# A change to a kernel

A Trainium2 kernel in Tile. Each change is traced through the code before it is run; then its result is given, and at the end why.

## The inputs

From the reference program:

~~~python
D_MODEL = 1024
BATCH = 1
SEQ = 4096
DEPTH = 1
CHUNK = 64
Q_BLOCK = 128
EPS = 1e-6
N_HEADS_A = 8
N_KV_A = 2
HEAD_DIM = 64
ROT_DIM = HEAD_DIM // 4
ROPE_THETA = 500000.0
N_IDX_HEADS = 8
IDX_DIM = 32
IDX_ROT_DIM = IDX_DIM // 4
TOPK_MAX = 256
WIDTH_A = N_HEADS_A * HEAD_DIM
POOL_WINDOWS = (2, 4, 8, 16)
N_POOL_GROUPS = 4
POOL_GROUP_DIM = 128
WIDTH_B = N_POOL_GROUPS * POOL_GROUP_DIM
N_BRANCHES = 2
SPLIT_SIZES = (
    WIDTH_A,
    N_KV_A * HEAD_DIM,
    N_KV_A * HEAD_DIM,
    N_IDX_HEADS * IDX_DIM,
    IDX_DIM,
    N_IDX_HEADS,
    WIDTH_A,
    WIDTH_B,
    WIDTH_B,
    N_BRANCHES * D_MODEL,
)
D_IN = int(sum(SPLIT_SIZES))
SPLIT_POINTS = [int(s) for s in np.cumsum(SPLIT_SIZES)[:-1]]
kernel_name = "hybrid_dsa_pool_gated_block"
_drawn_inputs = setup_inputs
def setup_inputs(seed: int = 0) -> dict:
    key = jax.random.key(seed)
    ks = jax.random.split(key, 13)
    f32 = jnp.float32
    x = jax.random.normal(ks[0], (BATCH, SEQ, D_MODEL), f32)
    offsets = jax.random.randint(ks[1], (BATCH, 1), 0, 100000, dtype=jnp.int32)
    positions = (jnp.arange(SEQ, dtype=jnp.int32)[None, :] + offsets).astype(jnp.int32)
    norm_g = 1.0 + 0.02 * jax.random.normal(ks[2], (DEPTH, D_MODEL), f32)
    w_in = jax.random.normal(ks[3], (DEPTH, D_MODEL, D_IN), f32) * D_MODEL ** -0.5
    merge_bias = 0.02 * jax.random.normal(ks[4], (DEPTH, N_BRANCHES, D_MODEL), f32)
    q_norm_g = 1.0 + 0.02 * jax.random.normal(ks[5], (DEPTH, HEAD_DIM), f32)
    k_norm_g = 1.0 + 0.02 * jax.random.normal(ks[6], (DEPTH, HEAD_DIM), f32)
    pool_w = jax.random.normal(ks[7], (DEPTH, N_POOL_GROUPS, POOL_GROUP_DIM, POOL_GROUP_DIM), f32) * POOL_GROUP_DIM ** -0.5
    pool_scale = 1.0 + 0.1 * jax.random.normal(ks[8], (DEPTH, WIDTH_B), f32)
    w_branch_a = jax.random.normal(ks[9], (DEPTH, WIDTH_A, D_MODEL), f32) * WIDTH_A ** -0.5
    w_branch_b = jax.random.normal(ks[10], (DEPTH, WIDTH_B, D_MODEL), f32) * WIDTH_B ** -0.5
    w_out = jax.random.normal(ks[11], (DEPTH, D_MODEL, D_MODEL), f32) * D_MODEL ** -0.5
    return {"x": x, "positions": positions, "norm_g": norm_g, "w_in": w_in,
            "merge_bias": merge_bias, "q_norm_g": q_norm_g, "k_norm_g": k_norm_g,
            "pool_w": pool_w, "pool_scale": pool_scale, "w_branch_a": w_branch_a,
            "w_branch_b": w_branch_b, "w_out": w_out}
def setup_inputs(seed=0):
    import zlib
    import numpy as np
    out = dict(_drawn_inputs(seed))
    spreads = {}
    factors = {'norm_g': 5.536, 'merge_bias': 8.0, 'q_norm_g': 8.0, 'k_norm_g': 8.0}
    for name, (base, spread) in spreads.items():
        noise = np.random.default_rng([zlib.crc32(name.encode()), seed]).standard_normal(out[name].shape)
        drawn = base * np.exp(spread * noise) if base else spread * noise
        out[name] = __import__('jax').numpy.asarray(drawn.astype(out[name].dtype))
    for name, factor in factors.items():
        out[name] = (out[name] * factor).astype(out[name].dtype)
    return out
~~~

## The kernel

This version passes the check below. Parts that the changes do not touch are left out, as marked.

~~~python
import math
from contextlib import ExitStack
from statistics import NormalDist
import numpy as np
import concourse.bass as bass
import concourse.tile as tile
from concourse import mybir
F32 = mybir.dt.float32
F32R = mybir.dt.float32r
BF = mybir.dt.bfloat16
I32 = mybir.dt.int32
U8 = mybir.dt.uint8
AF = mybir.ActivationFunctionType
OP = mybir.AluOpType
AX = mybir.AxisListType
PSUM = bass.MemoryType.PSUM
DRAM = bass.MemoryType.DRAM
S, D, P = 4096, 1024, 128
NB = S // P
KT = D // P
CH = 512
NCH = S // CH
EPS = 1e-6
C_Q, C_K, C_V, C_QI, C_KI, C_WI = 0, 512, 640, 768, 1024, 1056
C_ZA, C_U, C_ZB, C_GA, C_GB = 1064, 1576, 2088, 2600, 3624
NROW = 1064
INV_FREQ = [1.0, 0.1939227432012558, 0.03760603070259094, 0.007292664609849453,
            0.0014142135623842478, 0.00027424818836152554, 5.3182957344688475e-05,
            1.0313385246263351e-05,
            1.0, 0.03760603070259094, 0.0014142135623842478, 5.3182957344688475e-05]
# ... lines 31 to 36 stand in the diff
SGN = 1
WR = 2
WWAIT = 5
RL = 4
RLAG = 1
CHN = 4.0
SLK = 0.3
BKE = 2.0
BKA = 1.5
BKD = 3.0
PSS = 0.2
AHEAD = 0.03
def bc(ap, shape):
    return ap.to_broadcast(shape)
class K:
    def __init__(self, tc, a):
        self.tc, self.nc, self.a = tc, tc.nc, a
        self.es = ExitStack()
        self.cp = self.es.enter_context(tc.tile_pool(name="consts", reuse_waits="tile", bufs=1))
        self.dp = self.es.enter_context(tc.tile_pool(name="scratch", bufs=1, space=DRAM))
    def consts(self):
        nc, cp, a = self.nc, self.cp, self.a
        self.esi = ExitStack()
        ci = self.ci = self.esi.enter_context(self.tc.tile_pool(name="constsi", reuse_waits="tile", bufs=1))
        self.flag = cp.tile([P, NB], F32, name="flag")
        self.es1 = ExitStack()
        c1 = self.es1.enter_context(self.tc.tile_pool(name="consts1", reuse_waits="tile", bufs=1))
        ii = c1.tile([P, P], I32, name="ii")
        nc.gpsimd.iota(ii, pattern=[[1, P]], base=0, channel_multiplier=-1)
        self.ident = cp.tile([P, P], F32, name="ident")
        nc.vector.tensor_scalar(self.ident, ii, 0.0, None, op0=OP.is_equal)
        self.kis = ci.tile([P, S], F32R, name="kis")
        self.wi = ci.tile([P, NB, 8], F32, name="wi")
        self.qn2 = ci.tile([P, NB, 9], F32, name="qn2")
        self.cst = cp.tile([P, a["cst"].shape[1]], F32, name="cst")
# ... lines 72 to 74 left out
    def tables(self, pt):
        nc, a = self.nc, self.a
        with self.tc.tile_pool(name="prep", reuse_waits="tile", bufs=1) as sp:
            rows = sp.tile([28, P], F32, name="rows")
            nc.sync.dma_start(rows[0:8], a["norm_g"].rearrange("o (t p) -> (o t) p", p=P))
            nc.sync.dma_start(rows[8:24], a["merge_bias"].rearrange("o b (t p) -> (o b t) p", p=P))
            nc.sync.dma_start(rows[24:28], a["pool_scale"].rearrange("o (t p) -> (o t) p", p=P))
# ... lines 82 to 84 left out
            nc.sync.dma_start(gq[:, 0], bass.AP(tensor=a["q_norm_g"].tensor, offset=a["q_norm_g"].offset,
                                                ap=[[0, P], [1, 64]]))
            nc.sync.dma_start(gq[:, 1], bass.AP(tensor=a["k_norm_g"].tensor, offset=a["k_norm_g"].offset,
                                                ap=[[0, P], [1, 64]]))
            nc.sync.dma_start(self.cst, a["cst"])
            nc.vector.tensor_scalar(self.gqk[:, 0:8], bc(gq[:, 0:1], [P, 8, 64]), 0.125, None, op0=OP.mult)
            nc.vector.tensor_copy(self.gqk[:, 8:10], bc(gq[:, 1:2], [P, 2, 64]))
            pos_f = sp.tile([NB, P], F32, name="pos_f")
            nc.vector.tensor_copy(pos_f, pos_i)
            nc.tensor.transpose(pt[:, 0:28], rows, self.ident[:28, :28])
            nc.tensor.transpose(pt[:, 32:64], pos_f, self.ident[:NB, :NB])
            nc.vector.tensor_copy(self.col, pt[:, 0:28])
            pos = sp.tile([P, NB], F32, name="pos")
            nc.vector.tensor_copy(pos, pt[:, 32:64])
            sh = [P, NB, 12]
            ang = sp.tile(sh, F32, name="ang")
            nc.vector.tensor_tensor(ang, bc(pos[:, :, None], sh), bc(self.cst[:, None, 0:12], sh), op=OP.mult)
# ... lines 102 to 108 left out
            nc.vector.tensor_tensor(nl, n, nh, op=OP.subtract)
# ... lines 110 to 123 left out
    def rsqrt(self, pool, v, shape):
# ... lines 125 to 128 left out
        nc.vector.reciprocal(y, t)
# ... lines 130 to 133 left out
    def mm3(self, out, lh, ll, rh, rl, kt):
        nc = self.nc
        for k in range(kt):
            nc.tensor.matmul(out, lh(k), rh(k), start=(k == 0), stop=False)
            nc.tensor.matmul(out, lh(k), rl(k), start=False, stop=False)
            nc.tensor.matmul(out, ll(k), rh(k), start=False, stop=(k == kt - 1))
    def phase1(self):
        nc, tc, a = self.nc, self.tc, self.a
        self.rowD = self.dp.tile([S, NROW], F32, name="rowD")
# ... lines 143 to 145 left out
        with ExitStack() as es:
            sp = es.enter_context(tc.tile_pool(name="p1", reuse_waits="tile", bufs=2))
            esx = ExitStack()
            xp = esx.enter_context(tc.tile_pool(name="p1x", reuse_waits="tile", bufs=2, side="right"))
            wp = es.enter_context(tc.tile_pool(name="p1w", reuse_waits="tile", bufs=1))
            pp = es.enter_context(tc.tile_pool(name="p1ps", reuse_waits="tile", bufs=2, space=PSUM))
            X, H, M, R, W = {}, {}, {}, {}, {}
            gn = xp.tile([P, D], F32, name="gn", bufs=1)
            def ep():
                esx.close()
                self.esr = ExitStack()
                self.early = self.esr.enter_context(tc.tile_pool(name="a2e", reuse_waits="tile", bufs=2, side="right"))
# ... lines 158 to 161 left out
            def stats(t):
                rs = sp.tile([P, 1], F32, name="rs", bufs=3)
                sq = xp.tile([P, D], BF, name="sq")
                nc.scalar.activation(sq, X[t], AF.Square, accum_out=rs)
# ... lines 166 to 168 left out
            def transp(t, f):
# ... lines 170 to 172 left out
                pt = pp.tile([P, 4, P], F32, name="pt")
                for k in range(4):
                    c = (f * 4 + k) * P
                    nc.tensor.transpose(pt[:, k], X[t][:, c:c + P], self.ident)
                s = slice(f * 4, f * 4 + 4)
                nc.scalar.activation(h[:, s], pt, AF.Copy)
                nc.vector.tensor_tensor(l[:, s], pt, h[:, s].bitcast(F32), op=OP.subtract)
# ... lines 180 to 182 left out
            def project(t, key, c0=0, c1=None):
                if t not in M:
                    M[t] = (pp.tile([P, 1024], F32, name="ma"), pp.tile([P, 512], F32, name="mb"))
# ... lines 186 to 191 left out
            def evac(t):
                ma, mb = M.pop(t)
                r = sp.tile([P, NROW], F32, name="row", bufs=3)
                qk = ma[:, 0:640].rearrange("p (h d) -> p h d", d=64)
                sq = sp.tile([P, 10, 64], F32, name="sqk")
                nc.scalar.activation(sq, qk, AF.Square)
# ... lines 198 to 202 left out
                nc.vector.tensor_tensor(rq, qk, bc(ss[:, :, None], [P, 10, 64]), op=OP.mult)
                nc.scalar.activation(r[:, 640:768], ma[:, 640:768], AF.Copy)
                nc.scalar.activation(r[:, 768:NROW], mb[:, 0:296], AF.Copy)
                nc.gpsimd.tensor_tensor(rq, rq, self.gqk, op=OP.mult)
                ri = r[:, 768:1056].rearrange("p (h d) -> p h d", d=32)
                for v, h, half, o in ((rq, 10, 8, 0), (ri, 9, 4, 8)):
                    sh = [P, h, 2, half]
                    x12 = v[:, :, 0:2 * half].rearrange("p h (s e) -> p h s e", s=2)
                    mc = sp.tile(sh, F32, name=f"mc{half}")
                    ms = sp.tile(sh, F32, name=f"ms{half}")
                    cos = self.trig[:, t, None, None, o:o + half]
                    sin = self.trig[:, t, None, None, 12 + o:12 + o + half]
                    nc.gpsimd.tensor_tensor(mc, x12, bc(cos, sh), op=OP.mult)
                    nc.gpsimd.tensor_tensor(ms, x12, bc(sin, sh), op=OP.mult)
                    nc.gpsimd.tensor_tensor(x12[:, :, 0], mc[:, :, 0], ms[:, :, 1], op=OP.subtract)
                    nc.gpsimd.tensor_tensor(x12[:, :, 1], ms[:, :, 0], mc[:, :, 1], op=OP.add)
                nc.sync.dma_start(self.rowD[t * P:(t + 1) * P], r)
                R[t] = r
            def index_key(t):
                r = R.pop(t)
# ... lines 223 to 227 left out
                nc.gpsimd.tensor_copy(k4, bc(r[:, None, C_KI:C_KI + 32], [P, 4, 32]))
                pk = pp.tile([P, 4, P], F32, name="pt")
                nc.tensor.transpose(pk[:, 0], k4.rearrange("p r d -> p (r d)"), self.ident)
                ks = self.kis[:, t * P:(t + 1) * P]
                nc.scalar.activation(ks, pk[:, 0], AF.Copy)
                for p0 in (32, 96):
                    nc.vector.tensor_tensor(ks[p0:p0 + 32], pk[p0:p0 + 32, 0], ks[p0:p0 + 32].bitcast(F32),
                                            op=OP.subtract)
            def weights(key, c0, w):
# ... lines 237 to 240 left out
                for o in range(0, w, 128):
# ... lines 242 to 244 left out
                    todo.append((slice(o, e), raw[:, :, :e - o]))
                def part():
                    q, r = todo.pop(0)
                    nc.scalar.activation(hi[:, :, q], r, AF.Copy)
                    nc.vector.tensor_tensor(lo[:, :, q], r, hi[:, :, q].bitcast(F32), op=OP.subtract)
# ... lines 250 to 261 left out
            pg = pp.tile([P, 1024], F32, name="ma")
            for f in range(2):
                fs = slice(f * 512, f * 512 + 512)
                nc.tensor.matmul(pg[:, fs], one, grow[:, fs], start=True, stop=True)
            nc.scalar.activation(gn, pg, AF.Copy)
# ... lines 267 to 290 left out
            self.tables(pp.tile([P, 512], F32, name="pt"))
# ... lines 292 to 335 left out
    def split(self, pool, src, shape, name, bufs=2):
# ... lines 337 to 342 left out
    def guess(self, room, pc):
# ... lines 344 to 353 left out
        ks = take(1)
        nc.vector.tensor_reduce(ks, self.qn2[:, :, 8], axis=AX.X, op=OP.add)
        ones = take(P)
        nc.vector.memset(ones, 1.0 / (S * 32))
        nc.tensor.matmul(pc, ones, ks, start=True, stop=True)
# ... lines 359 to 375 left out
        nc.scalar.activation(sd, sd, AF.Sqrt, scale=m2)
        nc.vector.tensor_scalar(sd, sd, 1e-20, None, op0=OP.max)
        nc.vector.reciprocal(t, sd)
        for _ in range(3):
# ... lines 380 to 391 left out
    def phase_index(self):
# ... lines 393 to 398 left out
        es = ExitStack()
        sp = es.enter_context(tc.tile_pool(name="a2", reuse_waits="tile", bufs=2))
        rp = es.enter_context(tc.tile_pool(name="a2r", reuse_waits="tile", bufs=1))
        pp = es.enter_context(tc.tile_pool(name="a2ps", reuse_waits="tile", bufs=2, space=PSUM))
# ... lines 403 to 416 left out
        now = 0
        pend = []
        def later(n, f, *args):
            pend.append((now + n, f, args))
        def due():
            for x in [x for x in pend if x[0] <= now]:
                pend.remove(x)
                x[1](*x[2])
# ... lines 425 to 428 left out
        Q = {}
        def prep(b):
            q = sp.tile([P, 256], F32, name="qi")
            nc.sync.dma_start(q, self.rowD[b * P:(b + 1) * P, C_QI:C_QI + 256])
            t = sp.tile([P, 8, P], F32R, name="qT")
            yield
            q4 = [sp.tile([P, 4, 4, 32], F32, name="q4", bufs=2) for _ in range(2)]
            for f in range(2):
                nc.gpsimd.tensor_copy(q4[f], bc(q[:, f * P:(f + 1) * P].rearrange("p (h d) -> p h d", d=32)
                                                [:, :, None, :], [P, 4, 4, 32]))
                use("pool", 1.1)
            yield
            yield
            for f in range(2):
                yield
                pt = pp.tile([P, 4, P], F32, name="pt", bufs=1)
                for h in range(4):
                    nc.tensor.transpose(pt[:, h], q4[f][:, h].rearrange("p r d -> p (r d)"), self.ident)
                tp = use("pe", 0.44)
                yield
                sl = t[:, f * 4:f * 4 + 4]
                use("dve", 0.6, use("act", 0.48, tp) + 0.2)
                nc.scalar.activation(sl, pt, AF.Copy)
                v.tensor_tensor(sl[64:], pt[64:], sl[64:].bitcast(F32), op=OP.subtract)
            Q[b] = t
        def scores(b):
            L = P * (b + 1)
            acc = where[b]
            t = Q.pop(b)
            last = 8 * (-(-L // 1024))
            def piece(o, h):
                n = min(1024, L - o)
                ps = pp.tile([P, 1024], F32, name="ps")
# ... lines 462 to 464 left out
                tp = use("pe", n * 0.42e-3, ps_free[-2])
                me = len(ps_free)
                ps_free.append(tp + 1.2)
                def relu():
                    rl = sp.tile([P, 1024], F32, name="rl", bufs=RL)
# ... lines 470 to 504 left out
        def topk(g):
# ... lines 506 to 508 left out
            T = sp.tile([P, 8], F32, name="tk_t")[:, :n]
# ... lines 510 to 534 left out
            for i in range(7):
                SG = {}
                for j, b in enumerate(g):
                    L = P * (b + 1)
                    sg = SG[b] = sp.tile([P, S], mybir.dt.float8e4, name="sg", bufs=SGN)
                    for e, o in enumerate(range(0, L, EV)):
                        m = min(EV, L - o)
                        nc.scalar.activation(sg[:, o:o + m], where[b][:, o:o + m], AF.Sign, bias=T[:, j:j + 1],
                                             scale=-1.0, accum_out=s4[:, e, j:j + 1], saturate=False)
# ... lines 544 to 590 left out
        def finish(b, j, sg, T, ss):
            L = P * (b + 1)
            acc = where[b]
            n_p = -(-L // 1024)
# ... lines 595 to 600 left out
                z = sp.tile([P, 1024], F32, name="rl", bufs=RL)
# ... lines 602 to 607 left out
            sel = sp.tile([P, 4], F32, name="sel")
# ... lines 609 to 614 left out
            for p in range(n_p):
                o = p * 1024
                n = min(1024, L - o)
                bt = sp.tile([P, 1024], BF, name="bt", bufs=2)
# ... lines 619 to 636 left out
        def pool(c, g, pu, pz):
# ... lines 638 to 644 left out
            def sums():
                nc.gpsimd.tensor_copy(halo[g], u[:, w2:])
                use("pool", 0.2 + 0.62 * (g + 1))
                cur, lo, sh = u, 0, 1
                for i in range(g + 1):
                    nx = sp.tile([P, 16 + w2], F32, name=f"s{i % 2}", bufs=PB)
                    nc.gpsimd.tensor_tensor(nx[:, lo + sh:], cur[:, lo + sh:], cur[:, lo:16 + w2 - sh], op=OP.add)
                    cur, lo, sh = nx, lo + sh, sh * 2
                if c == 0:
                    nc.gpsimd.tensor_tensor(cur[:, 16:32], cur[:, 16:32], self.cst[:, 32 + 16 * g:48 + 16 * g],
                                            op=OP.mult)
                zs = sp.tile([P, w2], F32, name="zsm", bufs=3)
                v.tensor_tensor(zs, pz, sg, op=OP.mult)
                use("dve", 0.4)
                later(2, mean, cur, zs)
# ... lines 660 to 674 left out
            def mix(ph, pl, zs):
                pm = pp.tile([P, w2], F32, name="pd", bufs=3)
# ... lines 677 to 679 left out
            def scale(pm, zs):
# ... lines 681 to 724 left out
        def weight(s, m):
            def parts():
# ... lines 727 to 729 left out
                nc.scalar.activation(hi, raw, AF.Copy)
                use("act", 0.95)
                W[s, m] = (hi, lo)
                later(1, rest, raw, hi, lo)
            def rest(raw, hi, lo):
                nc.gpsimd.tensor_tensor(lo, raw, hi.bitcast(F32), op=OP.subtract)
# ... lines 736 to 738 left out
            later(1 if m < 2 else WWAIT, parts)
        def due_all():
            nonlocal now
            while pend:
                due()
                now += 1
        def load_b(pool, c):
            out = []
            for i in range(2):
                t = pool.tile([P, 4, CH], F32R, name=f"h{i}", bufs=1)
                nc.sync.dma_start(t.bitcast(F32), self.bD[i][:, :, c * CH:(c + 1) * CH].rearrange("k p n -> p k n"))
                out.append(t)
# ... lines 751 to 757 left out
        def project_b(s):
            G = []
            todo = [self.gD[8 + m, :, c * CH:(c + 1) * CH] for c in range(S // CH) for m in range(8)]
            for c in range(S // CH):
                if c + 1 < S // CH:
                    chunk(s, c + 1)
                bh, bl = H.pop((s, c))
                for m in range(8):
                    while len(G) < 3 and todo:
                        d = todo.pop(0)
                        G.append((d, sp.tile([P, CH], F32, name="sgm", bufs=SGB)))
                        nc.sync.dma_start(G[-1][1], d)
                    dst, gb = G.pop(0)
                    pd = pp.tile([P, CH], F32, name="pd", bufs=3)
                    wh, wl = (w[:, 4 * (m % 2):4 * (m % 2) + 4] for w in W[s, m // 2])
                    for k in range(4):
# ... lines 774 to 776 left out
                        if k == 1:
                            yield
# ... lines 779 to 782 left out
                    later(1, out)
                    yield
        def dense():
            for s, mine in enumerate(sweeps):
                if mine[0][0] == "y":
                    yield from project_b(s)
                    continue
                nxt = len(sweeps[s + 1]) if s + 1 < len(sweeps) else 0
                for c in range(S // w2):
                    if c + 1 < S // w2:
                        chunk(s, c + 1)
                    elif nxt:
                        chunk(s + 1, 0)
                    hh, hl = H.pop((s, c))
                    pu = None
                    for m, (kind, i) in enumerate(mine):
                        pd = pp.tile([P, w2], F32, name="pd", bufs=3)
                        wh, wl = W[s, m]
                        for k in range(KT):
# ... lines 802 to 805 left out
                            if k == 3:
                                yield
                        if kind == "u":
                            pu = pd
                        elif kind == "zb":
                            later(1, pool, c, i, pu, pd)
                        else:
                            later(1, gate, c, kind, i, pd)
                        if c == S // w2 - 1 and m < nxt:
                            weight(s + 1, m)
                        if c == S // w2 - 2 and m < 2 and nxt:
                            fetch(s + 1, m)
                        yield
        def slot(i):
            g = groups[i] if i < len(groups) else []
            q = groups[i - 1] if i > 0 else []
            L = sum(P * (b + 1) for b in g)
            n = sum(8 * -(-P * (b + 1) // 1024) for b in g)
            l = sum(P * (b + 1) for b in q)
            ve = n * 0.15 + L * 8 * 1.04e-3 + l * 3.2e-3 + (18 if q else 0) + 2 * len(q)
            sc = n * 0.05 + L * 8 * 0.834e-3 + 7 * (l * 0.834e-3 + 0.28 * evals(q)) + 1.0 * len(g)
# ... lines 827 to 832 left out
        slots = [slot(i) for i in range(len(groups) + 1)]
        total_t = sum(slots)
        di = dense()
        first = prep(order[0])
        for halves in range(8):
            now += 1
            due()
            next(di)
            next(first, None)
        self.guess(ring[:, RING - 1200:], pp.tile([P, w2], F32, name="pd", bufs=3)[:, 0:1])
        for _ in first:
            pass
        nxt = order[1:]
        ahead = iter(())
# ... lines 847 to 850 left out
        for i, t in enumerate(slots):
            chain = ahead
            ahead = topk(groups[i]) if i < len(groups) else None
            if ahead:
                next(ahead)
            wait = set(groups[i - 1]) if i > 0 else set()
            g = groups[i] if i < len(groups) else []
            total = sum(8 * (-(-P * (b + 1) // 1024)) for b in g)
            done = 0
            def walk():
                for b in g:
                    c = nxt.pop(0) if nxt else None
                    pr = prep(c) if c is not None else iter(())
                    n_s = 8 * (-(-P * (b + 1) // 1024))
                    d = 0
                    for j, _ in enumerate(scores(b)):
                        while d < 8 * (j + 1) / n_s:
                            next(pr, None)
                            d += 1
                        yield
            sc = walk()
            want = (max(rl_free), "act") if i > 0 else None
            while want or done < total:
                now += 1
                due()
                pe = clk["pe"]
                if wait <= ready:
                    while want and want[0] <= max(pe, clk[want[1]]) + SLK and clk[want[1]] <= pe + BKE:
                        want = next(chain, None)
                k = 0
                while done < total and k < 2 and ps_free[-2] <= clk["pe"] + PSS and clk["act"] <= pe + BKA and \
                        clk["dve"] <= pe + BKD and past + t * done / total <= total_t * (halves / 1024 + AHEAD):
                    done += 1
                    k += 1
                    next(sc)
                if next(di, 0) is None:
# ... lines 887 to 890 left out
            for _ in sc:
                pass
            past += t
        for _ in di:
            now += 1
            due()
        due_all()
        es.close()
        self.esr.close()
        self.phase_exact()
        self.esi.close()
    def phase_exact(self):
        nc, tc, a = self.nc, self.tc, self.a
        with ExitStack() as es:
            sp = es.enter_context(tc.tile_pool(name="x", reuse_waits="tile", bufs=1))
            pp = es.enter_context(tc.tile_pool(name="xps", reuse_waits="tile", bufs=1, space=PSUM))
            one = sp.tile([P, 1], F32, name="one")
            nc.vector.memset(one, 1.0)
            pc = pp.tile([1, NB], F32, name="pc")
            nc.tensor.matmul(pc, one, self.flag, start=True, stop=True)
            cnt = sp.tile([1, NB + 1], I32, name="cnt")
            tot = sp.tile([1, 1], F32, name="tot")
            nc.vector.tensor_reduce(tot, pc, axis=AX.X, op=OP.add)
            nc.vector.tensor_copy(cnt[:, 0:NB], pc)
            nc.vector.tensor_copy(cnt[:, NB:NB + 1], tot)
            total = nc.values_load(cnt[0:1, NB:NB + 1], min_val=0, max_val=S)
            with tc.If(total > 0):
                with tc.For_i(2, NB) as b:
                    nb = nc.values_load(cnt[0:1, bass.ds(b, 1)], min_val=0, max_val=P)
                    with tc.If(nb > 0):
                        self.exact_block(b)
    def exact_block(self, b):
        nc, tc, a = self.nc, self.tc, self.a
        v = nc.vector
        with ExitStack() as es:
            sp = es.enter_context(tc.tile_pool(name="xb", reuse_waits="tile", bufs=1))
            pp = es.enter_context(tc.tile_pool(name="xbps", reuse_waits="tile", bufs=1, space=PSUM))
            row = self.rowD.rearrange("(t p) c -> t p c", p=P)[bass.ds(b, 1)].rearrange("t p c -> (t p) c")
# ... lines 929 to 931 left out
            nc.sync.dma_start(lim, a["cst"][:, 96 + 7 * NB:96 + 8 * NB][:, bass.ds(b, 1)])
            q4 = sp.tile([P, 8, 4, 32], F32, name="q4")
            nc.gpsimd.tensor_copy(q4, bc(q[:, 0:256].rearrange("p (h d) -> p h d", d=32)[:, :, None, :], [P, 8, 4, 32]))
            t = sp.tile([P, 8, P], F32R, name="t")
            for f in range(2):
                pt = pp.tile([P, 4, P], F32, name="pt")
                for h in range(4):
                    nc.tensor.transpose(pt[:, h], q4[:, f * 4 + h].rearrange("p r d -> p (r d)"), self.ident)
                sl = t[:, f * 4:f * 4 + 4]
                nc.scalar.activation(sl, pt, AF.Copy)
                v.tensor_tensor(sl[64:], pt[64:], sl[64:].bitcast(F32), op=OP.subtract)
            acc = sp.tile([P, S], F32, name="acc")
            work = sp.tile([P, S], F32, name="work")
            for p in range(4):
# ... lines 946 to 949 left out
                v.tensor_scalar(acc[:, o:o + 1024], key, lim, -3e38, op0=OP.is_ge, op1=OP.mult)
                sm = sp.tile([P, 1024], F32, name="sm")
                for h in range(8):
                    ps = pp.tile([P, 1024], F32, name="ps", bufs=2)
                    for s in range(0, 1024, 512):
                        nc.tensor.matmul(ps[:, s:s + 512], t[:, h], self.kis[:, o + s:o + s + 512], start=True,
                                         stop=True)
                    rl = sp.tile([P, 1024], F32, name="rl", bufs=2)
                    nc.scalar.activation(rl, ps, AF.Relu)
                    w = q[:, C_WI - C_QI + h:C_WI - C_QI + h + 1]
                    if h == 0:
                        v.tensor_scalar(sm, rl, w, None, op0=OP.mult)
                    else:
                        v.scalar_tensor_tensor(sm, rl, w, sm, op0=OP.mult, op1=OP.add)
                v.tensor_tensor(acc[:, o:o + 1024], acc[:, o:o + 1024], sm, op=OP.add)
            v.tensor_copy(work, acc)
            m8 = sp.tile([P, 8], F32, name="m8")
            for _ in range(32):
                v.max(m8, work)
                v.match_replace(out=work, in_to_replace=m8, in_values=work, imm_value=-3.3e38)
            v.tensor_tensor(work, work, acc, op=OP.is_equal)
            bt = sp.tile([P, S], BF, name="bt")
            v.tensor_scalar(bt, work, -1e30, None, op0=OP.mult)
            nc.sync.dma_start(self.biasD[bass.ds(b, 1)].rearrange("t p c -> (t p) c"), bt)
    def phase_attention(self):
        nc, tc, a = self.nc, self.tc, self.a
        self.oD = self.dp.tile([4, P, S], F32, name="oD")
        es = ExitStack()
# ... lines 978 to 990 stand in the diff
                nc.gpsimd.memset(bt[0:64, L - 64:L], -1e30)
# ... lines 992 to 1114 stand in the diff
        es = ExitStack()
        sp = es.enter_context(tc.tile_pool(name="c", reuse_waits="tile", bufs=2))
        wp = es.enter_context(tc.tile_pool(name="cw", reuse_waits="tile", bufs=1))
        pp = es.enter_context(tc.tile_pool(name="cps", reuse_waits="tile", bufs=2, space=PSUM))
        v = nc.vector
        w2 = 2 * P
        A, Y = {}, {}
        def load(c):
            cs = slice(c * w2, (c + 1) * w2)
            A[c] = []
            for kk in range(4):
                o = sp.tile([P, w2], F32, name="o", bufs=3)
                nc.sync.dma_start(o, self.oD[kk, :, cs])
                z = sp.tile([P, w2], F32, name="z", bufs=3)
                nc.sync.dma_start(z, self.gD[16 + kk, :, cs])
                v.tensor_tensor(o, o, z, op=OP.mult)
                A[c].append(self.split(sp, o, [P, w2], "a", bufs=8))
        wa_h = wp.tile([P, 4, D], F32R, name="wah")
        wa_l = wp.tile([P, 4, D], F32R, name="wal")
        wo_h = wp.tile([P, KT, D], F32R, name="woh")
        wo_l = wp.tile([P, KT, D], F32R, name="wol")
        def put(h, l, k, rows):
            raw = sp.tile([P, D], F32, name="raw", bufs=4)
            for p0, r0, n, src in rows:
                nc.sync.dma_start(raw[p0:p0 + n], src[r0:r0 + n])
            nc.scalar.activation(h[:, k], raw, AF.Copy)
            v.tensor_tensor(l[:, k], raw, h[:, k].bitcast(F32), op=OP.subtract)
        def branch(c):
            cs = slice(c * w2, (c + 1) * w2)
            Y[c] = []
            for m in range(8):
# ... lines 1146 to 1149 left out
                ms = slice(m * P, (m + 1) * P)
                pa = pp.tile([P, w2], F32, name="pa", bufs=4)
# ... lines 1152 to 1155 left out
                Y[c].append(self.split(sp, ga, [P, w2], "y", bufs=17))
                yield
        def project(c):
            for t in range(2):
                rows = slice(c * w2 + t * P, c * w2 + (t + 1) * P)
                for f in range(2):
                    fs = slice(f * 512, f * 512 + 512)
                    x = sp.tile([P, 512], F32, name="x", bufs=3)
                    nc.sync.dma_start(x, a["x"][0, rows, fs])
                    po = pp.tile([P, 512], F32, name="po")
                    ts = slice(t * P, (t + 1) * P)
                    self.mm3(po, lambda k: Y[c][k][0][:, ts], lambda k: Y[c][k][1][:, ts], lambda k: wo_h[:, k, fs],
                             lambda k: wo_l[:, k, fs], KT)
                    v.tensor_tensor(x, po, x, op=OP.add)
                    nc.sync.dma_start(a["out"][0, rows, fs], x)
                    yield
        n_c = S // w2
        for kk in range(4):
            src = a["w_branch_a"][0]
            put(wa_h, wa_l, kk, [(0, kk * 64, 64, src), (64, 256 + kk * 64, 64, src)])
        load(0)
        for _ in branch(0):
            pass
        load(1)
        for k in range(KT):
            put(wo_h, wo_l, k, [(0, k * P, P, a["w_out"][0])])
        for c in range(n_c):
            b = branch(c + 1) if c + 1 < n_c else iter(())
            if c + 2 < n_c:
                load(c + 2)
            next(b, None)
            for _ in project(c):
                next(b, None)
# ... lines 1189 to 1195 stand in the diff
    for g in range(4):
        w = 2 << g
        c[:, 32 + 16 * g:48 + 16 * g] = [w / min(t + 1, w) for t in range(16)]
    nd = NormalDist()
    target = 252.5
    for b in range(2, NB):
        for half in range(2):
            n = P * b + 64 * (half + 1)
            z = nd.inv_cdf(1 - target / n)
            v = (z - 0.08, (z * z - 1) / 6, z / 3, (target / n) / nd.pdf(z), P * (b + 1) / 2 + target,
# ... lines 1206 to 1211 stand in the diff
def kernel(x, positions, norm_g, w_in, merge_bias, q_norm_g, k_norm_g, pool_w, pool_scale,
           w_branch_a, w_branch_b, w_out):
    import concourse.bacc as bacc
    from concourse.bass_utils import run_bass_kernel_spmd
    values = (x, positions, norm_g, w_in, merge_bias, q_norm_g, k_norm_g, pool_w, pool_scale,
              w_branch_a, w_branch_b, w_out)
    arrays = {n: np.ascontiguousarray(v) for n, v in zip(NAMES, values)}
    arrays["cst"] = cst_array()
    nc = bacc.Bacc("TRN2", target_bir_lowering=False, num_devices=1)
    a = {n: nc.dram_tensor(n, v.shape, mybir.dt.from_np(v.dtype), kind="ExternalInput").ap()
         for n, v in arrays.items()}
    a["out"] = nc.dram_tensor("out", x.shape, F32, kind="ExternalOutput").ap()
    with tile.TileContext(nc) as tc:
        k = K(tc, a)
        with k.es:
            k.consts()
            k.phase1()
            k.phase_index()
            k.phase_attention()
            k.phase_out()
    r = run_bass_kernel_spmd(nc, [arrays], core_ids=[0])
    return r.results[0]["out"]
~~~

## The check

Each version is built for the chip and then run in the instruction-level simulator with its race detector on. The run must end, and the outputs must be finite and agree with the reference within bounds. A version can fail by a data race, a semaphore race, a deadlock, NaN or inf, wrong values, a read of memory that it has not written, or a refusal by the build. The simulator fills memory that was never written with NaN and refuses most reads of bytes that still belong to an earlier tile. Tile gives a tile its slot at its first write; tiles of one tag take their slots in the order in which the code first writes them, while other ready work may be reordered; a deadlock over slots is found when the kernel is built. The race detector takes semaphore waits and drains, with what follows from them, as order. Queue order serves between TensorE's matmuls and transposes, except in the row-tile case below; on another engine it does not order a compute instruction's write after an earlier compute instruction's read, whatever the distance. It also counts as data races, when nothing orders them, two engines on one PSUM bank and 32-partition quadrant, reads included; two matmuls from different row tiles of one tiling mode into one bank and quadrant; and two Pool instructions in which different Q7 cores both read or both write the same 16 partitions, the cores being counted from each operand's start partition. A wait on an engine's compute instruction covers its earlier compute instructions. Most reads of SBUF or PSUM bytes last written under another tensor's name are refused, padding included.

## Change 1, to the kernel above

~~~diff
--- before.py
+++ after.py
@@ -31,6 +31,17 @@
 TWO_PI = (6.28125, 0.0019350051879882812, 3.019813448190689e-07, 1.0253376606378076e-11)
 MAGIC = 12582912.0
 LAG = 2
+SB = 3
+TB = 5
+FL = 4
+FB = 0
+FD = 4
+FE = 2
+AL = 4
+AP = 6
+AD = 10
+SPD = 1
+BTL = 5
 EV = 2048
 PB = 1
 SGB = 4
@@ -978,13 +989,35 @@
         sp = es.enter_context(tc.tile_pool(name="b", reuse_waits="tile", bufs=2))
         rp = es.enter_context(tc.tile_pool(name="br", reuse_waits="tile", bufs=1))
         pp = es.enter_context(tc.tile_pool(name="bps", reuse_waits="tile", bufs=1, space=PSUM))
-        ks = [rp.tile([P, S], F32R, name=f"ks{g}") for g in range(2)]
+        es.enter_context(tc.manual_schedule())
+        v, act, pe = nc.vector, nc.scalar, nc.tensor
+        ks = rp.tile([P, 2, S], F32R, name="ks")
+        k2 = rp.tile([P, 2, S], F32R, name="k2")
         vv = rp.tile([P, NB, 128], F32, name="vv")
-        v = nc.vector
-        Q, BI, ST = {}, {}, {}
-        def prep(b):
+        id4 = rp.tile([P, 4, P], BF, name="id4")
+        v.tensor_copy(id4, bc(self.ident[:, None, :], [P, 4, P]))
+        ones = rp.tile([P, 64], F32, name="ones")
+        v.memset(ones, 1.0)
+        sel = self.cst[:, 96 + 8 * NB:96 + 8 * NB + 4]
+        units = [(b, half) for b in range(NB) for half in range(2)]
+        flat = [(u, kt) for u, (b, _) in enumerate(units) for kt in range(b + 1)]
+        L_, Q, BI, BT, MX, T, ACC, PV = {}, {}, {}, {}, {}, {}, {}, {}
+        pend = []
+        step = 0
+        def st():
+            return pp.tile([P, 4, P], F32, name="st", bufs=SB)
+        def later(n, f, *args):
+            pend.append((step + n, f, args))
+        def due():
+            for x in [x for x in pend if x[0] <= step]:
+                pend.remove(x)
+                x[1](*x[2])
+        def load(b):
             rows = slice(b * P, (b + 1) * P)
             L = P * (b + 1)
+            qk = sp.tile([P, 640], F32, name="qk")
+            nc.sync.dma_start(qk, self.rowD[rows, 0:640])
+            nc.sync.dma_start(vv[:, b], self.rowD[rows, C_V:C_V + 128])
             bt = sp.tile([P, S], BF, name="bias")
             if b < 2:
                 nc.gpsimd.memset(bt[:, :L], 0.0)
@@ -992,123 +1025,191 @@
             else:
                 nc.sync.dma_start(bt[:, :L], self.biasD[b, :, :L])
             BI[b] = bt
-            qk = sp.tile([P, 640], F32, name="qk")
-            nc.sync.dma_start(qk, self.rowD[rows, 0:640])
-            nc.sync.dma_start(vv[:, b], self.rowD[rows, C_V:C_V + 128])
             q2 = sp.tile([P, 10, 2, 64], F32, name="q2", bufs=1)
             nc.gpsimd.tensor_copy(q2, bc(qk.rearrange("p (h d) -> p h d", d=64)[:, :, None, :], [P, 10, 2, 64]))
-            pt = pp.tile([P, 4, P], F32, name="pt", bufs=3)
+            L_[b] = q2
+        def prep(b):
+            rows = slice(b * P, (b + 1) * P)
+            q2 = L_.pop(b)
+            pt = st()
             for g in range(2):
-                nc.tensor.transpose(pt[:, g], q2[:, 8 + g].rearrange("p r d -> p (r d)"), self.ident)
-            for g in range(2):
-                kt = ks[g][:, rows]
-                nc.scalar.activation(kt, pt[:, g], AF.Copy)
-                v.tensor_tensor(kt[64:], pt[64:, g], kt[64:].bitcast(F32), op=OP.subtract)
-            qh = sp.tile([P, 8, P], F32R, name="qh")
-            ql = sp.tile([P, 8, P], F32R, name="ql")
+                pe.transpose(pt[:, g], q2[:, 8 + g].rearrange("p r d -> p (r d)"), self.ident)
+            kt = ks[:, :, rows]
+            act.activation(kt, pt[:, 0:2], AF.Copy)
+            act.activation(k2[0:64, :, rows], pt[0:64, 0:2], AF.Copy)
+            act.activation(k2[64:68, :, rows], bc(sel[64:68, 0:2][:, :, None], [4, 2, P]), AF.Copy)
+            v.tensor_tensor(kt[64:], pt[64:, 0:2], kt[64:].bitcast(F32), op=OP.subtract)
+            qh = sp.tile([P, 8, P], F32R, name="qh", bufs=3)
+            ql = sp.tile([P, 8, P], F32R, name="ql", bufs=3)
+            Q[b] = (qh, ql)
             for f in range(2):
-                pt = pp.tile([P, 4, P], F32, name="pt", bufs=3)
+                pt = st()
                 for h in range(4):
-                    nc.tensor.transpose(pt[:, h], q2[:, f * 4 + h].rearrange("p r d -> p (r d)"), self.ident)
+                    pe.transpose(pt[:, h], q2[:, f * 4 + h].rearrange("p r d -> p (r d)"), self.ident)
                 sl = slice(f * 4, f * 4 + 4)
-                nc.scalar.activation(qh[:, sl], pt, AF.Copy)
-                v.tensor_tensor(ql[:, sl], pt, qh[:, sl].bitcast(F32), op=OP.subtract)
-            Q[b] = (qh, ql)
-        def logits(b, half):
+                act.activation(qh[:, sl], pt, AF.Copy)
+                v.tensor_tensor(ql[0:64, sl], pt[0:64], qh[0:64, sl].bitcast(F32), op=OP.subtract)
+        def flip(b, k0):
+            if k0 == 0:
+                BT[b] = sp.tile([P, NB, P], BF, name="bT")
+            n = min(FL, b + 1 - k0)
+            pt = st().rearrange("p j q -> p (j q)").bitcast(BF).rearrange("p (k q) -> p k q", q=P)
+            for i in range(n):
+                pe.transpose(pt[:, i], BI[b][:, (k0 + i) * P:(k0 + i + 1) * P], id4[:, 0])
+            act.activation(BT[b][:, k0:k0 + n], pt[:, 0:n], AF.Copy)
+        def maxima(u):
+            b, half = units[u]
             L = P * (b + 1)
-            qh, ql = Q[b]
-            heads = (2 * half, 2 * half + 1, 4 + 2 * half, 5 + 2 * half)
-            tiles = {}
-            rl = sp.tile([P, 4], F32, name="rl")
-            for j, h in enumerate(heads):
+            qh = Q[b][0]
+            mf = sp.tile([P, 4], F32, name="mf", bufs=4)
+            n_c = -(-L // 1024)
+            for j in range(4):
+                h = 2 * half + j % 2 + 4 * (j // 2)
                 mx = sp.tile([P, 4], F32, name="mx", bufs=4)
-                ll = sp.tile([P, 4], F32, name="ll", bufs=4)
-                n_c = -(-L // 1024)
                 for c in range(n_c):
                     o = c * 1024
                     n = min(1024, L - o)
                     ps = pp.tile([P, 1024], F32, name="ps", bufs=2)
                     for s in range(0, n, 512):
                         e = min(n, s + 512)
-                        kk = ks[h // 4][:, o + s:o + e]
-                        nc.tensor.matmul(ps[:, s:e], qh[:, h], kk, start=True, stop=False)
-                        nc.tensor.matmul(ps[:, s:e], ql[:, h], kk, start=False, stop=True)
-                    if c % 2 == 0:
-                        tiles[j, c // 2] = sp.tile([P, 2048], F32, name="S", bufs=12)
-                    st = tiles[j, c // 2]
-                    q = (c % 2) * 1024
-                    v.tensor_tensor_reduce(out=st[:, q:q + n], in0=ps[:, :n], in1=BI[b][:, o:o + n], scale=1.0,
+                        pe.matmul(ps[:, s:e], qh[:, h], ks[:, j // 2, o + s:o + e], start=True, stop=True)
+                    jk = sp.tile([P, 1024], BF, name="jk")
+                    v.tensor_tensor_reduce(out=jk[:, :n], in0=ps[:, :n], in1=BI[b][:, o:o + n], scale=1.0,
                                            scalar=-3e38 if c == 0 else mx[:, c - 1:c], op0=OP.add, op1=OP.max,
-                                           accum_out=mx[:, c:c + 1])
-                    yield n * 0.85e-3
-                v.tensor_scalar(mx[:, n_c - 1:n_c], mx[:, n_c - 1:n_c], -1.0, None, op0=OP.mult)
-                n_p = -(-L // 2048)
-                for p in range(n_p):
-                    n = min(2048, L - p * 2048)
-                    st = tiles[j, p]
-                    nc.scalar.activation(st[:, :n], st[:, :n], AF.Exp, bias=mx[:, n_c - 1:n_c],
-                                         accum_out=ll[:, p:p + 1])
-                if n_p == 2:
-                    v.tensor_tensor(ll[:, 0:1], ll[:, 0:1], ll[:, 1:2], op=OP.add)
-                v.reciprocal(rl[:, j:j + 1], ll[:, 0:1])
-            ST[b, half] = (tiles, rl)
-        cnt = [0]
-        def values(b, half):
-            tiles, rl = ST.pop((b, half))
-            pv = pp.tile([P, 2 * P], F32, name="pv")
-            late = []
-            for kt in range(b + 1 + LAG):
-                if kt <= b:
-                    o = (kt % 16) * P
-                    pt = pp.tile([P, 4, P], F32, name="pt", bufs=3)
-                    for j in range(4):
-                        nc.tensor.transpose(pt[:, j], tiles[j, kt // 16][:, o:o + P], self.ident)
-                    tt = sp.tile([P, 4, P], F32, name="tt", bufs=4)
-                    cnt[0] += 5
-                    if cnt[0] >= 8:
-                        cnt[0] -= 8
-                        nc.scalar.activation(tt, pt, AF.Copy)
-                    else:
-                        v.tensor_copy(tt, pt)
-                    late.append((kt, tt))
-                    yield 0.5
-                if len(late) > (LAG if kt <= b else 0):
-                    k, tp = late.pop(0)
-                    for g in range(2):
-                        nc.tensor.matmul(pv[64 * g:64 * g + 64], vv[:, k, 64 * g:64 * g + 64], tp[:, 2 * g:2 * g + 2],
-                                         start=(k == 0), stop=(k == b))
-                    yield 0.41
-            pr = pp.tile([P, 4, P], F32, name="pt", bufs=3)
+                                           accum_out=mf[:, j:j + 1] if c == n_c - 1 else mx[:, c:c + 1])
+                    yield (j * L + o + n) / (4 * L)
+            MX[u] = mf
+        def spread(u):
+            b, half = units[u]
+            pm = st()
+            pe.matmul(pm[64:68, 0], MX.pop(u), self.ident, start=True, stop=True)
+            ql = Q[b][1].rearrange("p (g h) q -> p g h q", g=2)
+            for i in range(2):
+                act.activation(ql[64:68, :, 2 * half + i], bc(pm[64:68, 0:1], [4, 2, P]), AF.Copy,
+                               scale=sel[64:68, 2 + i:3 + i])
+        def logits(u, kt):
+            b, half = units[u]
+            qh, ql = Q[b]
+            o = slice(kt * P, (kt + 1) * P)
+            s = st()
+            on = (kt + 1) * FB // 16 > kt * FB // 16
+            for g in range(2):
+                hs = slice(4 * g + 2 * half, 4 * g + 2 * half + 2)
+                out = s[:, 2 * g:2 * g + 2]
+                pe.matmul(out, ks[:, g, o], qh[:, hs], start=True, stop=False)
+                pe.matmul(out, k2[0:68, g, o], ql[0:68, hs], start=False, stop=not on)
+            mask = bc(BT[b][:, kt:kt + 1], [P, 4, P])
+            if kt % 2 == 0:
+                T[u, kt // 2] = sp.tile([P, 2, 4, P], F32, name="tt", bufs=TB)
+            t = T[u, kt // 2][:, kt % 2]
+            if on:
+                pe.matmul(s, id4[:, 0], mask, start=False, stop=True)
+                act.activation(t, s, AF.Exp)
+            else:
+                v.tensor_tensor(t, s, mask, op=OP.add)
+                act.activation(t, t, AF.Exp)
+            p = kt // 2
+            if kt % 2 == 1 and p > 0:
+                if p == 1:
+                    ACC[u] = sp.tile([P, 2, 4, P], F32, name="acc")
+                first = T[u, 0] if p == 1 else ACC[u]
+                nc.gpsimd.tensor_tensor(ACC[u], first, T[u, p], op=OP.add)
+        def values(u, kt):
+            b, half = units[u]
+            if kt == 0:
+                PV[u] = pp.tile([P, 2, P], F32, name="pv")
+            pv = PV[u]
+            t = T[u, kt // 2][:, kt % 2]
+            for g in range(2):
+                pe.matmul(pv[64 * g:64 * g + 64], vv[:, kt, 64 * g:64 * g + 64], t[:, 2 * g:2 * g + 2],
+                          start=(kt == 0), stop=(kt == b))
+            if kt == b:
+                ov = sp.tile([P, 2, P], F32, name="ov")
+                act.activation(ov, pv, AF.Copy)
+                del PV[u]
+                later(FD, sums, u, ov)
+        def sums(u, ov):
+            b, half = units[u]
+            n = b + 1
+            parts = []
+            if n >= 4:
+                parts += [ACC[u][:, 0], ACC[u][:, 1]]
+            elif n >= 2:
+                parts += [T[u, 0][:, 0], T[u, 0][:, 1]]
+            if n % 2:
+                parts.append(T[u, n // 2][:, 0])
+            ps = st()
+            for i, x in enumerate(parts):
+                for g in range(2):
+                    pe.matmul(ps[64 * g:64 * g + 64, 0:2], ones, x[:, 2 * g:2 * g + 2], start=(i == 0),
+                              stop=(i == len(parts) - 1))
+            sm = sp.tile([P, 2, P], F32, name="sm")
+            act.activation(sm, ps[:, 0:2], AF.Copy)
+            for p in range((n + 1) // 2):
+                del T[u, p]
+            ACC.pop(u, None)
+            later(FE, inverse, u, ov, sm)
+        def inverse(u, ov, sm):
+            pt = st()
+            for i in range(2):
+                pe.transpose(pt[:, i], sm[:, i], self.ident)
+            rl = sp.tile([P, 2, 2], F32, name="rl")
+            v.reciprocal(rl, pt[:, 0:2].rearrange("p i (g d) -> p i g d", g=2)[:, :, :, 0])
             r4 = sp.tile([P, 2, 2, 64], F32, name="r4")
-            nc.gpsimd.tensor_copy(r4, bc(rl.rearrange("p (g i) -> p i g", g=2)[:, :, :, None], [P, 2, 2, 64]))
+            act.activation(r4, bc(rl[:, :, :, None], [P, 2, 2, 64]), AF.Copy)
+            later(FE, close, u, ov, r4)
+        def close(u, ov, r4):
+            b, half = units[u]
+            pt = st()
             for i in range(2):
-                nc.tensor.transpose(pr[:, i], r4[:, i].rearrange("p g d -> p (g d)"), self.ident)
-            rr = sp.tile([P, 2, P], F32, name="rr")
-            nc.scalar.activation(rr, pr[:, 0:2], AF.Copy)
-            ot = sp.tile([P, 2, P], F32, name="ot")
-            v.tensor_tensor(ot, pv.rearrange("p (i q) -> p i q", i=2), rr, op=OP.mult)
+                pe.transpose(pt[:, i], r4[:, i].rearrange("p g d -> p (g d)"), self.ident)
+            v.tensor_tensor(ov, pt[:, 0:2], ov, op=OP.mult)
             for i in range(2):
-                nc.sync.dma_start(self.oD[2 * half + i, :, b * P:(b + 1) * P], ot[:, i])
-        units = [(b, half) for b in range(NB) for half in range(2)]
-        prep(0)
-        for _ in logits(0, 0):
-            pass
-        for i, (b, half) in enumerate(units):
-            nxt = units[i + 1] if i + 1 < len(units) else None
-            if half == 0 and b + 1 < NB:
-                prep(b + 1)
-            gen = logits(*nxt) if nxt else iter(())
-            tot = 4 * P * (nxt[0] + 1) * 0.85e-3 if nxt else 1
-            done, have = 0.0, 0.0
-            for w in values(b, half):
-                done += w
-                while have < tot * done / (0.91 * (b + 1)):
-                    x = next(gen, None)
-                    if x is None:
-                        break
-                    have += x
-            for _ in gen:
-                pass
+                nc.sync.dma_start(self.oD[2 * half + i, :, b * P:(b + 1) * P], ov[:, i])
+        state = {"u": -1, "f": 1.0, "gen": None, "load": 0, "prep": 0, "flip": []}
+        def ahead(i):
+            j = min(i + AL + AP, len(flat) - 1)
+            u, kt = flat[j]
+            for b in range(state["prep"], min(NB, units[min(u + 1, len(units) - 1)][0] + 1)):
+                while state["load"] <= b:
+                    load(state["load"])
+                    state["load"] += 1
+                prep(b)
+                state["prep"] += 1
+            j = min(i + AL + AP + AD, len(flat) - 1)
+            u, kt = flat[j]
+            nb = units[min(u + 1, len(units) - 1)][0]
+            while state["load"] <= min(nb, state["prep"]):
+                load(state["load"])
+                state["load"] += 1
+        def reach(i):
+            if i >= len(flat):
+                goal = len(units)
+            else:
+                u, kt = flat[i]
+                goal = u + 1 + (kt + 1) / (units[u][0] + 1)
+            while state["u"] + state["f"] < goal - 1e-9 and not (state["u"] == len(units) - 1 and state["f"] >= 1):
+                if state["f"] >= 1:
+                    state["u"] += 1
+                    state["f"] = 0.0
+                    state["gen"] = maxima(state["u"])
+                state["f"] = next(state["gen"])
+                if state["f"] >= 1:
+                    next(state["gen"], None)
+                    later(SPD, spread, state["u"])
+        flips = [(sum(2 * (x + 1) for x in range(b)) + k0, b, k0) for b in range(NB) for k0 in range(0, b + 1, FL)]
+        n = len(flat)
+        for step in range(-AL, n + LAG + FD + 2 * FE + 1):
+            if step < n:
+                ahead(step)
+                reach(step + AL)
+            while flips and flips[0][0] <= step + BTL:
+                flip(*flips.pop(0)[1:])
+            due()
+            if 0 <= step < n:
+                logits(*flat[step])
+            if 0 <= step - LAG < n:
+                values(*flat[step - LAG])
         es.close()
     def phase_out(self):
         nc, tc, a = self.nc, self.tc, self.a
@@ -1189,7 +1290,7 @@
                 next(b, None)
         es.close()
 def cst_array():
-    c = np.zeros((P, 96 + 8 * NB), np.float32)
+    c = np.zeros((P, 100 + 8 * NB), np.float32)
     c[:, 0:12] = np.array(INV_FREQ, np.float32)
     c[:, 12:21] = np.arange(9)
     c[:, 21:30] = np.arange(9) - 1
@@ -1206,6 +1307,9 @@
                  P * (b + 1) / 2 - target, -2.0 ** -100 * (1 + (n + 1) * 2.0 ** -23), n)
             for i, x in enumerate(v):
                 c[64 * half:64 * half + 64, 96 + NB * i + b] = x
+    for j in range(4):
+        c[64 + j, 96 + 8 * NB + j // 2] = 1
+        c[64 + j, 98 + 8 * NB + j % 2] = -1
     return c
 NAMES = ("x", "positions", "norm_g", "w_in", "merge_bias", "q_norm_g", "k_norm_g", "pool_w", "pool_scale",
          "w_branch_a", "w_branch_b", "w_out")
~~~

### Trace

1. The hunks, in order.
   - Constants: `SB=3`, `TB=5`, `FL=4`, `FB=0`, `FD=4`, `FE=2`, `AL=4`, `AP=6`, `AD=10`, `SPD=1`, `BTL=5`.
   - Pools and setup: `tc.manual_schedule()` is entered. `ks` becomes one tile, and `k2`, `id4`, `ones` and `sel` are new.
   - `load`/`prep`: loads are split from transposes, PSUM tag `pt` becomes `st`, `k2[64:68]` is filled, and `qh`/`ql` get 3 slots.
   - `flip`, `maxima`, `spread`: a transposed mask `bT`, maxima in `mf`, and a fold of the negated maximum into rows 64 to 67 of `ql`.
   - `logits`/`values`: transposed logits into `tt`, Pool sums into `acc`, `pv` evacuated to `ov`.
   - `sums`, `inverse`, `close`: the denominators, with tiles `sm`, `rl`, `r4`.
   - Driver: one step loop with deferred calls.
   - `cst_array`: four more columns.

2. PSUM space. `st` takes 3 slots of [P,4,P] F32, 2 KiB each, so 3 banks. `ps` takes 2 slots of 4 KiB, so 4 banks. `pv` is `[P, 2, P]` in a pool with `bufs=1`, so 1 bank. That is 8 banks and fits exactly.

3. SBUF space, in KiB: ks 32, k2 32, vv 16, bias 16, bT 16, qh+ql 24, tt 20, acc 8, qk 5, q2 5, jk 4, ov+sm+r4 6, id4 1, and small ones. That is about 185. The surviving printed constants add a few KiB. Against about 208 usable there is room.

4. Does the algebra of the fold hold? `cst_array` sets row 64+j, column `96+8*NB+j//2`, to 1 and column `98+8*NB+j%2` to -1. So `k2[64+j, g]` is 1 only for g = j//2, and `ql[64+j, g, 2*half+i]` is -mx_j only for i = j%2. For head (g, i) the four rows add exactly -mx for j = 2g+i. `maxima` uses `h = 2*half + j%2 + 4*(j//2)`, the same numbering. Rounding of the maximum reaches numerator and denominator alike. `self.cst` takes its width from `a["cst"].shape[1]`, so the new columns are loaded.

5. Are the operands written before they are read? `pe.matmul(out, k2[0:68, g, o], ql[0:68, hs]...)` reads rows 0 to 67. `prep` writes `k2[0:64]`, `k2[64:68]` and `ql[0:64]`, and `spread` writes `ql[64:68]` for the heads of its half. K = 68 starts at row 0, and `pm[64:68, 0]` starts at partition 64. Both are at allowed starts.

6. The mask: `flip` transposes bf16 into an `st` tile viewed as bf16, 4 blocks of 256 bytes, each even and aligned. The Trainium skill's PSUM page says a transpose writes the input dtype uncast and that such aligned pairs land at their own addresses. ScalarE may read bf16 from PSUM. With `FB=0`, `on` is never true, so `stop=not on` closes each group and VectorE adds the mask.

7. Slots of `tt`. First writes fall at steps 0, 1, 2, 4, 6, 8, 9, 11, 12, 14, 16. The sixth (step 8) needs u0's tile, last read by `sums(u0)` at step 6. The tenth (step 14) needs u4's first tile: u4 ends at step 8, its last `values` is at 10, `sums` at 14, and `due()` comes before `logits` in the loop. It closes by order within one step. For larger b the pair tiles are released sooner.

8. Slots of `bT` (2). Block starts are 0, 2, 6, 12. `flip(2, 0)` comes when `6 <= step + 5`, at step 1, ahead of `logits(u1, 0)`, the last reader of `BT[0]`. Is this a cycle? ScalarE waits at the copy into `BT[2]`. The awaited reader is VectorE's `v.tensor_tensor(t, s, mask, op=OP.add)`, whose TensorE inputs need an `st` slot. At step 1 the `st` tiles not yet released by a blocked ScalarE are the flip's and at most a `spread` tile, which leaves one of three. u1's own spread was queued at an earlier step. With each engine merely kept in code order this wait can be met, though a single global order would already stop here.

9. Slots of `ov`. `ov = sp.tile([P, 2, P], F32, name="ov")` gives no `bufs`, and its pool is `name="b", ... bufs=2`. So there are two slots.
   - `flat` is (u0,0), (u1,0), (u2,0), (u2,1), (u3,0), (u3,1), and so on.
   - `values(*flat[step - LAG])` with LAG 2 reaches u0 at step 2, u1 at step 3, and u2's last tile (index 3) at step 5.
   - `ov` is therefore first written at steps 2, 3 and 5.
   - u0's chain: `later(FD, sums...)` puts `sums` at 6, `later(FE, inverse...)` puts it at 8, and `later(FE, close...)` puts it at 10.
   - `close` reads and writes `ov` and then sends it by DMA, so u0's slot is held until step 10, and u1's until step 11.

10. Can the step 5 write be met? `act.activation(ov, pv, AF.Copy)` for u2 is a ScalarE instruction that waits for the release of u0's `ov`, that is, for `close(u0)`. `close(u0)` needs `r4`, written by `act.activation(r4, ...)` at step 8, and this in turn needs `sm`, written by `act.activation(sm, ps[:, 0:2], AF.Copy)` at step 6. Both are ScalarE instructions behind the `ov` write in code order. Under `tc.manual_schedule()`, taken as keeping the written order per engine, ScalarE waits for work that only its own later instructions can start. The Trainium skill's PSUM page calls ScalarE's queue strict FIFO, so nothing overtakes at run time. This is a cycle over slots.

11. Is there an escape? Another slot would need u1 closed, at step 11, which is later still. `del PV[u]` and `ACC.pop` drop Python names only; `ov` stays in the deferred call and is read later. Only if the builder still moved ready ScalarE work ahead of the blocked copy could `sm` and `r4` of u0 pass. Later units do not collide: with n = b+1 of 4 or more, two units span at least 8 steps.

12. The rest, briefly. `sm` first writes are at 6, 7, 9, and u0's is released at 8. `r4` is at 8, 9, 11, with release at 10. `acc` is at 15, 19, 23, with u6 released at 21. The last `close` falls at n+9, and the loop runs through n+10. None adds a fault.

13. Weighing: data flow, operand rules and space hold. The two-slot `ov` held for 8 steps, against a third write 3 steps after the first, gives a ScalarE self-wait in the very first units, independent of data and timing. The `bT` wait at step 1 points the same way under a stricter order. The forecast is a deadlock reported when the kernel is built; the remaining doubt is how strictly `manual_schedule` holds the order.

Verdict before the run: it deadlocks (chance of passing: 17 in 100).

### Result

The version deadlocked.

~~~text
DeadlockException: Deadlock detected!
Tile bias_30184 (needed by I-30185, InstDMACopy from kernel.py::1026) is waiting for a slot of tag 'bias' (without tag= or offset=, a tile's tag is its name) of pool 'b' (bufs=2); all of that tag's slots are held by bias_30123, bias_30154.
Tile qh_30290 (needed by I-30297, InstActivation from kernel.py::1050) is waiting for a slot of tag 'qh' (without tag= or offset=, a tile's tag is its name) of pool 'b' (bufs=3); all of that tag's slots are held by qh_30104, qh_30135, qh_30165.
Tile ps_30325 (needed by I-30326, InstMatmult from kernel.py::1075) is waiting for a slot of tag 'ps' (without tag= or offset=, a tile's tag is its name) of pool 'bps' (bufs=2); all of that tag's slots are held by ps_30314, ps_30319.
If the tiles on a line above must be live at the same time, raise bufs= for their tag or give some of them another tag.
  line 1328, in kernel: with tile.TileContext(nc) as tc:
~~~

## Trying a fix

The `qh` line names the closing edge: line 1050, `act.activation(qh[:, sl], pt, AF.Copy)`, wants a fourth `qh` with three held. `prep(b)` runs at step max(-4, b*b - AL - AP), so `prep(3)` runs at -1; block 0's `qh` is read until `logits(u1, 0)` at step 1. ScalarE stops, VectorE waits at its `ql`, the reductions release no `ps`, and TensorE stops at line 1075 before those logits. The `bias` wait follows: block 1 still has reductions to run. `AP = 6` with `bufs=3` set it off; a fourth slot for `qh` and `ql` keeps the lookahead. Steps 9 and 10 found the same slip in `ov`: writes at 2, 3, 5, 7, 10, closes from step 10, so two slots cannot serve; six leave margin for stores queued behind bias loads.

~~~diff
--- before.py
+++ after.py
@@ -1040,6 +1040,6 @@
             act.activation(k2[64:68, :, rows], bc(sel[64:68, 0:2][:, :, None], [4, 2, P]), AF.Copy)
             v.tensor_tensor(kt[64:], pt[64:, 0:2], kt[64:].bitcast(F32), op=OP.subtract)
-            qh = sp.tile([P, 8, P], F32R, name="qh", bufs=3)
-            ql = sp.tile([P, 8, P], F32R, name="ql", bufs=3)
+            qh = sp.tile([P, 8, P], F32R, name="qh", bufs=4)
+            ql = sp.tile([P, 8, P], F32R, name="ql", bufs=4)
             Q[b] = (qh, ql)
             for f in range(2):
@@ -1125,5 +1125,5 @@
                           start=(kt == 0), stop=(kt == b))
             if kt == b:
-                ov = sp.tile([P, 2, P], F32, name="ov")
+                ov = sp.tile([P, 2, P], F32, name="ov", bufs=6)
                 act.activation(ov, pv, AF.Copy)
                 del PV[u]
~~~

With four slots `prep(4)` at step 6 needs block 0, finished at step 1; later blocks have more room. The seventh `ov` write, at step 17, needs the close of step 10. Space grows by 8 and 4 KiB to about 197, under the roughly 200 KiB that the passing version's pools took. The `bT` wait at step 1 has a free `st` slot and no spread beside it. Remaining doubt: values or a race that the deadlock hid. Chance of passing: 75 in 100.

The patched version passed the check.

The run confirms that the two enlargements together cure the deadlock without the values fault or race the forecast feared; the patched version was not run on a chip. Neither hunk was run alone, so `ov` as a second fault rests on the count. Four `ov` slots would satisfy the written order; six is margin. The lookahead and every deferred call stay, at a cost of 12 KiB per partition. No other printed tag needs mending by count.

## Why change 1 failed

The rule, from the message and the code: under `tc.manual_schedule()` a slot wait must not depend on work written later on an engine that this wait blocks, directly or through another engine's queue. Before the change, `prep(b + 1)` was written after both `logits` calls of block b-1, the block whose `qh` slot it reused. Likewise `ot` was written and sent off within one `values` call, so no later unit's work stood between.

The same rule condemns two slots for `ov`, where the wait is ScalarE's on its own later instructions.

On a chip. The build stops while the instructions are being ordered, so no program exists and nothing reaches a chip.

On a chip. The build stops while the instructions are being ordered, so no program exists and nothing reaches a chip.

The trace in hindsight. The outcome was right by a wrong cause: steps 9 and 10 blamed `ov`, but the reported stop comes before `logits(u0, 0)`, so before any `ov` write. The slots of `qh`, `bias` and `ps` were never walked through time, only summed for space, and step 12's "None adds a fault" passed over them.

Step 13 rests on the `ov` wait of step 5, while the reported stop falls around steps -1 and 0.

The `ov` arithmetic of steps 9 and 10 recounts correctly; as a second fault it was masked. Step 11's "Later units do not collide" misses u6, whose n is 4: it writes `ov` at loop step 17, and with two slots that write needs the close of u4, at loop step 18.

What steps 8 and 13 say of `bT` under a stricter order did not come into play: the patched version passes with `BTL = 5` and two `bT` slots. The results fit the reading that `manual_schedule` keeps each engine's order.

To carry over. When a hand-scheduled loop issues loads and preparation ahead, walk the loop steps, prologue included, for every rotating tag: a tile's first write past `bufs` adds no wait on later work of its own when it is written after the last reader of the slot it reuses. If it is written earlier, check that neither this reader nor anything it needs is written later on an engine that the wait blocks.
